# A change to a kernel

A Trainium2 kernel in raw Bass. Each change is traced through the code before it is run; then its result is given, and at the end why.

## The inputs

From the reference program:

~~~python
D_MODEL = 1024
BATCH = 1
SEQ = 256
DEPTH = 1
D_MIX = D_MODEL
N_MIXERS = 4
GROUP_W = D_MIX // N_MIXERS
HEAD_DIM = 64
N_HEADS_GROUP = GROUP_W // HEAD_DIM
QK_SCALE = HEAD_DIM ** -0.5
POOL_WINDOWS = (2, 4, 8, 16)
POOL_CH = GROUP_W // len(POOL_WINDOWS)
MAX_WINDOW = 16
RWKV_DECAY_LORA = 64
RWKV_A_LORA = 64
RWKV_GATE_LORA = 128
RWKV_COLS = 3 * GROUP_W + RWKV_DECAY_LORA + RWKV_A_LORA + RWKV_GATE_LORA
RWKV_GN_EPS = 64e-5
GLA_GATE_LORA = 16
GLA_GATE_TAU = 16.0
GLA_COLS = 4 * GROUP_W + GLA_GATE_LORA
CHUNK = 64
D_IN = GROUP_W + 4 * GROUP_W + RWKV_COLS + GLA_COLS
D_FF = 2816
NORM_EPS = 1e-6
GATE_FLOOR = 1e-30
DEPTH_2 = 2
GRID_W = 64
NA_HEADS = 16
NA_HEAD_DIM = D_MODEL // NA_HEADS
NA_WIN_H = 8
NA_WIN_W = 16
MLA_HEADS = 16
MLA_Q_LORA = D_MODEL // 4
MLA_KV_LORA = D_MODEL // 8
MLA_NOPE = 64
MLA_ROPE = 32
MLA_V = 64
ROPE_THETA = 10000.0
Q_BLOCK = 128
FFN_DIM = 2816
N_EXPERTS = 8
TOP_K = 2
EXPERT_DIM = 1792
_drawn_inputs = setup_inputs
def setup_inputs(seed=0):
    out = dict(first_inputs(seed))
    for name, value in second_inputs(seed + 1).items():
        if name != "x":
            out[name + "_2"] = value
    return out
def setup_inputs(seed=0):
    import zlib
    import numpy as np
    out = dict(_drawn_inputs(seed))
    spreads = {}
    factors = {'pool_b': 6.183,
     'rwkv_k_k': 3.78,
     'rwkv_ln_b': 8.0,
     'na_rpb_2': 4.934,
     'mla_q_norm_2': 8.0,
     'mla_kv_norm_2': 8.0,
     'final_norm_2': 5.563}
    for name, (base, spread) in spreads.items():
        noise = np.random.default_rng([zlib.crc32(name.encode()), seed]).standard_normal(out[name].shape)
        drawn = base * np.exp(spread * noise) if base else spread * noise
        out[name] = __import__('jax').numpy.asarray(drawn.astype(out[name].dtype))
    for name, factor in factors.items():
        out[name] = (out[name] * factor).astype(out[name].dtype)
    return out
~~~

## The kernel

This version passes the check below. Parts that the changes do not touch are left out, as marked.

~~~python
from itertools import zip_longest
from contextlib import ExitStack
import numpy as np
import concourse.bass as bass
from concourse import mybir
F32 = mybir.dt.float32
F32R = mybir.dt.float32r
BF16 = mybir.dt.bfloat16
U32 = mybir.dt.uint32
ALU = mybir.AluOpType
ACT = mybir.ActivationFunctionType
AX_X = mybir.AxisListType.X
P = 128
T = 256
D = 1024
KT = D // P
NB = T // P
CW = 256
CHUNK = KT * CW
FFN_UNITS = 2816 // CW
EXPERTS = 8
EXPERT_UNITS = 1792 // CW
SLOTS = P
G = 256
GT = G // P
HD = 64
# ... lines 27 to 31 left out
ADA_W = 384
ADA_UNITS = 2 * 6 * D // ADA_W
MODS = 6 * KT
AH = 16
GRID = 64
ROWS = T // GRID
WIN_H, WIN_W = 8, 16
QL, ROPE, QH = 256, 32, 96
EPS = 1e-6
GN_EPS = 64e-5
QK_SCALE = HD ** -0.5
NEG = -1e30
VECTORS = [
# ... lines 45 to 50 left out
NVEC = sum(n for _, n in VECTORS)
# ... lines 52 to 54 left out
def shape_constants():
    s, t = np.arange(P)[:, None], np.arange(P)[None, :]
    main = {"ident": s == t, "ones": np.ones((P, P)), "headsum": s // HD == t // HD}
    same = s // RCHUNK == t // RCHUNK
# ... lines 59 to 66 left out
    w = np.array([2, 4, 8, 16])[(np.arange(GT)[None, :] * 2 + np.arange(P)[:, None] // 64)]
    count = np.minimum(np.arange(T)[None, None, :] + 1, w[:, :, None])
    main["invcount"] = (np.float32(1) / count.astype(np.float32)).reshape(P, GT * T)
    e = np.arange(EXPERTS)
# ... lines 71 to 79 stand in the diff
    ang = np.concatenate([(pos // GRID).astype(np.float32)[:, None] * inv,
                          (pos % GRID).astype(np.float32)[:, None] * inv], axis=-1).astype(np.float32)
    cos, sin = np.ones((P, T)), np.zeros((P, T))
    cos[HD:QH] = np.repeat(np.cos(ang), 2, axis=1).T
    sin[HD:QH] = np.repeat(np.sin(ang), 2, axis=1).T
    turn = np.zeros((P, P))
    for i in range(ROPE // 2):
        a, b = HD + 2 * i, HD + 2 * i + 1
        turn[b, a], turn[a, b] = -1.0, 1.0
# ... lines 89 to 93 left out
    def pack(parts):
        at, where = 0, {}
# ... lines 96 to 98 left out
        return np.ascontiguousarray(np.concatenate([a.astype(np.float32) for a in parts.values()], 1)), where
    return pack(main), pack(attn)
class Lane:
    def __init__(self, sem):
        self.sem, self.n, self.queue, self.seen = sem, 0, [], {}
    def mark(self):
        return (self.sem, self.n)
    def wait(self, *marks):
        for m in marks:
            if m is None:
                continue
            sem, value = m
            if value > 0 and self.seen.get(sem.name, 0) < value:
                self.seen[sem.name] = value
                self.queue.append(lambda e, s=sem, v=value: e.wait_ge(s, v))
    def step(self, make, *after):
        self.wait(*after)
        self.n += 1
        self.queue.append(lambda e: make(e).then_inc(self.sem, 1))
        return self.mark()
    def plain(self, make):
        self.queue.append(make)
# ... lines 121 to 128 left out
def build_program(nc, a, out):
    (_, MAIN), (_, ATT) = shape_constants()
    stack = ExitStack()
    with stack:
        def sb(name, shape, dt=F32, ctx=stack):
            return ctx.enter_context(nc.sbuf_tensor("sb_" + name, shape, dt))
        def sem(name):
            return stack.enter_context(nc.semaphore(name))
        bank = [stack.enter_context(nc.psum_tensor(f"bank{i}", [P, 512], F32)) for i in range(8)]
        pe, act, dve, pool, sp = (Lane(sem("done_" + n)) for n in ("pe", "act", "dve", "pool", "sp"))
        raw = [sb(f"raw{s}", [P, CHUNK]) for s in range(3)]
        whi = [sb(f"whi{s}", [P, CHUNK], F32R) for s in range(3)]
        wlo = [sb(f"wlo{s}", [P, CHUNK], F32R) for s in range(3)]
# ... lines 142 to 155 left out
        cst = sb("cst", [P, sum(n for _, n in MAIN.values())])
        vec = sb("vec", [P, NVEC])
        epss = sb("epss", [P, 2])
        sums = sb("sums", [P, NB, 2])
# ... lines 160 to 162 left out
        def C(name, p0=0, p1=P):
            at, n = MAIN[name]
            return cst[p0:p1, at:at + n]
        def V(name, i=0, p0=0, p1=P):
            return vec[p0:p1, VEC[name] + i:VEC[name] + i + 1]
        ident, ones = C("ident"), C("ones")
        def dma(lane, dst, src, name, *after):
            s = sem("in_" + name)
            lane.wait(*after)
            lane.queue.append(lambda e: e.dma_start(dst, src).then_inc(s, 16))
            return (s, 16)
# ... lines 174 to 176 left out
        def meet():
            release()
            for l in (pe, act, dve, pool):
                l.wait(*scratch_free[0])
            return scratch_free[0]
        s_raw = [sem(f"raw_landed{s}") for s in range(3)]
        s_hi = [sem(f"high_ready{s}") for s in range(3)]
        s_lo = [sem(f"low_ready{s}") for s in range(3)]
        s_used = [sem(f"weights_used{s}") for s in range(3)]
        uses = [0, 0, 0]
        turn = [0]
        split_ahead = []
        for s in range(3):
# ... lines 190 to 203 stand in the diff
        def high(e, s, n):
            e.wait_ge(s_raw[s], 16 * n + 16)
            e.wait_ge(s_used[s], n + 1)
            e.activation(whi[s][:, :], raw[s][:, :], ACT.Copy).then_inc(s_hi[s], 1)
        def low(e, s, n):
            e.wait_ge(s_hi[s], n + 2)
            e.tensor_tensor(wlo[s][:, :], raw[s][:, :], whi[s][:, :], ALU.subtract).then_inc(s_lo[s], 1)
        def fetch(src):
            if split_ahead and src is not None and split_ahead[0][2] is src:
                s, nth, _ = split_ahead.pop(0)
# ... lines 214 to 225 left out
        def ahead(*srcs):
            for src in srcs:
                split_ahead.append((*fetch_now(src), src))
        def product(e, dst, w, x_parts, first, last, skip=False):
# ... lines 230 to 235 left out
        def square_sum(src, tiles, dst, *after):
            marks = []
# ... lines 238 to 245 left out
        def inv_root(dst, src, scale, eps, *after):
            bias = epss[:, 0:1] if eps == EPS else epss[:, 1:2]
            m = act.step(lambda e: e.activation(dst, src, ACT.Sqrt, bias=bias, scale=scale), *after)
            return dve.step(lambda e: e.reciprocal(dst, dst), m)
        def split_xn(m):
            parts = []
# ... lines 252 to 258 left out
        s_acc, s_sum, s_scaled = sem("accumulated"), sem("residual_added"), sem("gate_applied")
        s_sq, s_part, s_root, s_inv, s_diag = (
            sem("x_" + n) for n in ("squared", "sum_started", "root", "inverse_root", "diagonal"))
        s_turned, s_xn, s_high, s_low = (sem("xn_" + n) for n in ("turned", "scaled", "high", "low"))
        s_dummy = sem("root_table")
        tally = {"acc": 0, "sum": 0, "scaled": 0, "stat": 0, "diag": 0, "turned": 0, "xn": 0, "table": 0}
        HALVES = [(b, f) for b in range(NB) for f in range(2)]
# ... lines 266 to 270 left out
        def advance(acc, form, row=None, m_row=None, scale_row=None, m_scale=None, end=False):
# ... lines 272 to 278 left out
            def v_add(e, i):
                b, f = HALVES[i]
                src, dst = bank[i][:, :], halves(x, b, f)
                e.wait_ge(*acc[i])
                if form == "half":
                    e.scalar_tensor_tensor(dst, src, 0.5, dst, ALU.mult, ALU.add).then_inc(s_sum, 1)
                elif form == "plain":
                    e.tensor_tensor(dst, src, dst, ALU.add).then_inc(s_sum, 1)
                else:
                    t = (sq if f else rstd)[:, :, :].rearrange("p k t -> p (k t)")
                    if i == 0:
                        e.wait_ge(*m_row)
                    e.tensor_tensor(t, src, row[:, f * 512:(f + 1) * 512], ALU.mult).then_inc(s_scaled, 1)
                    e.wait_ge(s_scaled, g0 + i + 1)
                    e.tensor_tensor(dst, t, dst, ALU.add).then_inc(s_sum, 1)
            def v_part(e, b):
                e.wait_ge(s_sq, 4 * q0 + 2 * b + 1)
                e.tensor_scalar(part[:, b:b + 1], sums[:, b, 0:1], EPS, None, ALU.add).then_inc(s_part, 1)
# ... lines 297 to 321 left out
            def a_square(e, i):
                b, f = HALVES[i]
                if adds:
                    at = i + 1
                    if scale_row is not None and i == 3:
                        at += 2
                    e.wait_ge(s_sum, s0 + at)
                else:
                    e.wait_ge(*acc[i])
# ... lines 331 to 334 left out
            def a_root(e, b):
                e.wait_ge(s_part, NB * q0 + b + 1)
                e.wait_ge(s_sq, 4 * q0 + 2 * b + 2)
                e.activation(root[:, b:b + 1], sums[:, b, 1:2], ACT.Sqrt, bias=part[:, b:b + 1]).then_inc(s_root, 1)
# ... lines 339 to 345 left out
            dve.plain(dve_part)
            act.plain(act_part)
            at = s0 + adds
            if scale_row is None:
# ... lines 350 to 356 stand in the diff
            def tile(k):
                return bank[k % 4][:, k // 4 * T:(k // 4 + 1) * T]
            def pe_part(e):
                for b in range(NB):
                    e.wait_ge(s_diag, d0 + b + 1)
                    for i in range(4):
                        if b == 0 and i == 2:
                            e.wait_ge(*added[3])
                        for k in (i, i + 4):
                            l = e.matmul(tile(k)[:, b * P:(b + 1) * P], x[:, b, k * P:(k + 1) * P], diag(b),
                                         start=True, stop=True)
                        if b == NB - 1:
# ... lines 369 to 374 stand in the diff
                        e.wait_ge(s_low, x0 + k - 3)
                    kw = {"scale": gain(k)}
                    if shift is not None:
                        kw["bias"] = shift(k)
# ... lines 379 to 384 stand in the diff
                                               ALU.mult, ALU.subtract).then_inc(s_low, 1)
                    else:
                        e.tensor_copy(xhi[:, k, :], xn[:, k, :]).then_inc(s_high, 1)
                        e.wait_ge(s_high, tally_high[0] + k + 1)
                        e.tensor_tensor(xlo[:, k, :], xn[:, k, :], xhi[:, k, :], ALU.subtract).then_inc(s_low, 1)
            tally_high = [tally.get("high", 0)]
            if keep:
                tally["high"] = tally_high[0] + KT
            pe.plain(pe_part)
# ... lines 394 to 407 stand in the diff
            if not rolled:
                with ExitStack() as own:
                    hhi2.append(sb(f"hhi_odd{u0}", [P, 2, T], F32R, ctx=own))
                    hlo2.append(sb(f"hlo_odd{u0}", [P, 2, T], F32R, ctx=own))
            hb = len(hhi2)
            (A_, na, _), (B_, nb, _) = split_ahead
            split_ahead.clear()
# ... lines 415 to 419 left out
            acc = [(s_acc, acc0 + i + 1) for i in range(3)] + [(s_used[A_], na + n + 2)]
# ... lines 421 to 431 left out
            def sp_ada(e, j):
                if ada_first + j:
                    e.wait_ge(s_ada, ada_first + j)
                e.dma_start(ada_raw[:, :, :], a["ada"][ada_first + j]).then_inc(s_ada_raw, 16)
            def a_hhi(e, j):
# ... lines 437 to 439 left out
                e.activation(hbuf(j)[0][:, :, :], h[:, :, :], ACT.Copy).then_inc(s_hhi, 1)
            def a_silu(e, j):
                e.wait_ge(s_used[A_], b0[A_] + j + 2)
# ... lines 443 to 445 left out
            def v_hlo(e, j):
                e.wait_ge(s_hhi, u0 + j + 1)
                hi, lo = hbuf(j)
                e.tensor_tensor(lo[:, :, :], h[:, :, :], hi[:, :, :], ALU.subtract).then_inc(s_hlo, 1)
            def v_mult(e, j):
# ... lines 451 to 456 left out
                else:
                    e.tensor_tensor(h[:, :, :], sil[:, :, :], UP[:, :], ALU.mult).then_inc(s_ctmp, 1)
                    e.wait_ge(s_ctmp, j + 1)
                    e.tensor_tensor(h[:, :, :], h[:, :, :], weight(j), ALU.mult).then_inc(s_mult, 1)
# ... lines 461 to 474 left out
            def p_ada(e, j):
                g = ada_first + j
                e.wait_ge(s_ada, g + 1)
                for i in range(ADA_W // P):
                    at = g * (ADA_W // P) + i
                    l = e.matmul(MODP[:, at:at + 1], ada_acc[:, i * P:(i + 1) * P], ones[:, 0:1], start=True, stop=True)
                l.then_inc(s_adr, 1)
            def p_in(e, j, s, dst, free_sem):
                e.wait_ge(s_lo[s], b0[s] + j + 2)
                if not isinstance(j, int) or u0 + j > 0:
                    e.wait_ge(free_sem, u0 + j)
                for m in range(CW // P):
                    for k in range(KT):
                        l = product(e, dst[:, m * T:(m + 1) * T], wtile(s, k * CW + m * P),
# ... lines 489 to 498 stand in the diff
                                    (xhi[:, k, :], xlo[:, k, :]), k == 0 and m == 0, k == KT - 1, skip=True)
                l.then_inc(s_used[A_], 1)
            def p_down(e, j, s, nth, last=False):
                e.wait_ge(s_lo[s], nth + 2)
                e.wait_ge(s_hlo, u0 + j + 1)
                hi, lo = hbuf(j)
                first = isinstance(j, int) and j == 0
                for k in range(2):
                    for i, (b, f) in enumerate(HALVES):
                        cols = slice(k * D + f * 512, k * D + (f + 1) * 512)
                        ts = slice(b * P, (b + 1) * P)
                        l = product(e, bank[i][:, :], (hi[:, k, ts], lo[:, k, ts]), (whi[s][:, cols], wlo[s][:, cols]),
                                    first and k == 0, last and k == 1)
                        if last and k == 1 and i < 3:
# ... lines 513 to 518 stand in the diff
                load(e, A_, b0[A_] + j + 2, w[j + 2, 0])
                load(e, C_, b0[C_] + j + 1, w[j + 1, 2])
            def act_unit(e, j):
                a_hhi(e, j - 1)
                high(e, B_, b0[B_] + j)
# ... lines 524 to 550 left out
            def sp_ffn(e):
# ... lines 552 to 554 left out
                if has_ada(0):
                    if ada_after is not None:
                        e.wait_ge(*ada_after)
# ... lines 558 to 628 left out
        def linear(chunks, evac, parts, following):
            marks, done, slots = [], [], []
            n = len(chunks)
            def run_first(e, s, dst):
                for k in range(KT):
                    e.wait_ge(*parts[k])
# ... lines 635 to 651 left out
            for c, (src, form) in enumerate(chunks):
                s, nth = fetch(src)
                slots.append(s)
                pe.wait((s_lo[s], nth + 2), marks[c - 3] if c >= 3 else None)
# ... lines 656 to 666 left out
        def project(chunks, parts, following):
# ... lines 668 to 670 left out
            def run(e, s, nth, c):
                e.wait_ge(s_lo[s], nth + 2)
                for kk in range(2):
                    k = 2 * c + kk
                    e.wait_ge(*parts[k])
# ... lines 676 to 688 left out
        s_out = sem("stored")
        def finish(acc, form, row, m_row, final, m_final):
            added = advance(acc, form, row, m_row, final, m_final)
            def sp_finish(e):
                for i, (b, f) in enumerate(HALVES):
                    e.wait_ge(*added[i])
# ... lines 695 to 697 left out
        def fork(flag, m_flag, fits, general):
            lanes = (sp, act, dve, pe, pool)
            for l in lanes:
                l.wait(m_flag)
# ... lines 702 to 724 left out
        def gate_rows(wanted):
# ... lines 726 to 728 left out
            def follow(i):
                n = i // 2
                if i % 2 == 0 and n < len(pieces):
                    layer, part_, dst, f = pieces[n]
                    at = part_ * KT + 4 * f
# ... lines 734 to 741 left out
                if i % 2 == 0 and 0 < n <= len(pieces):
                    _, _, dst, f = pieces[n - 1]
                    kept[n - 1] = act.step(lambda e: e.activation(dst[:, f * 512:(f + 1) * 512], bank[6][:, :],
                                                                  ACT.Copy), summed[n - 1])
            return follow, kept
        env = dict(locals())
        act.plain(root_table)
        tally["table"] += 1
        first = {n: (a[n][0, 0], a[n][0, 1]) for n in ("ffn1", "ffn2", "ffn3", "moe")}
# ... lines 751 to 762 stand in the diff
        acc = token_mixer(env, m)
        m = norm(acc, "plain", lambda k: V("norm_ffn2", k), None, False)
        flat_xn = xn[:, :, :].rearrange("p k t -> p (k t)")
# ... lines 766 to 772 stand in the diff
                                                    vec[:, b:b + MODS], ALU.add), (s_adr, pieces))
            for i in (1, 4):
                sl = mod[:, layer, i * KT:(i + 1) * KT]
                mt = dve.step(lambda e, sl=sl: e.tensor_scalar_add(sl, sl, 1.0), mt)
            act.wait(mt)
            dve.wait(mt)
        def M(layer, i):
            return lambda k: mod[:, layer, i * KT + k:i * KT + k + 1]
# ... lines 781 to 787 stand in the diff
            e.wait_ge(*m[-1])
            e.activation(flat_xn[:, 0:D], spare[:, D:2 * D], ACT.Copy).then_inc(s_kept, 1)
        acc = ffn(a["ffn3"], FFN_UNITS, 2 * FFN_UNITS, ADA_UNITS - 2 * FFN_UNITS, m, chunks["mla_o"][:2],
                  ada_after=(s_kept, 1), prelude=keep_row)
        take_mod(1, ADA_UNITS)
        m = norm(acc, "row", M(1, 1), M(1, 0), True, row=flat_xn[:, 0:D], m_row=(s_kept, 1))
        acc, m_row, m_row2 = latent(env, m)
        m = norm(acc, "row", M(1, 4), M(1, 3), True, row=spare[:, 0:D], m_row=m_row)
        (A_, na, _), (B_, nb, _) = split_ahead
        C_, w_moe = turn[0], a["moe"]
        for s, n, src in ((C_, uses[C_], w_moe[0, 2]), (A_, na + 1, w_moe[1, 0]), (B_, nb + 1, w_moe[1, 1])):
            sp.plain(lambda e, s=s, n=n, src=src: load(e, s, n, src))
        with ExitStack() as ctx:
# ... lines 801 to 806 left out
            def dense():
                for l in (pe, dve):
                    l.wait(mc)
                acc = ffn(a["moe"], EXPERTS * EXPERT_UNITS, 0, 0, m, [], rolled=True, weight=lambda j: (
# ... lines 811 to 813 left out
            def sparse():
                acc = dispatched(env, ctx, comb, pos, taken, mc, row, m_row2)
# ... lines 816 to 824 left out
def token_mixer(env, m_in):
    a, sb, bank, pe, act, dve, pool = (env[n] for n in ("a", "sb", "bank", "pe", "act", "dve", "pool"))
    C, V, ident, ones, dma, meet = (env[n] for n in ("C", "V", "ident", "ones", "dma", "meet"))
    linear, square_sum, inv_root, rstd, y = (env[n] for n in ("linear", "square_sum", "inv_root", "rstd", "xn"))
    with ExitStack() as outer:
# ... lines 830 to 853 left out
        two = lambda z: z.rearrange("p (k t) -> p k t", k=GT)
# ... lines 855 to 877 left out
        for l in (pe, act, dve, pool):
            l.wait(*ready, *w_lora, *w_pool, m_unit, m_zero)
# ... lines 880 to 885 left out
        pool.wait(m_zero)
# ... lines 887 to 894 left out
        def AC(o, i, f, *after, bias=None, scale=None):
            kw = {}
# ... lines 897 to 910 left out
        def gated_attention(bufs, banks, q, k, g, vt, dst, *after):
# ... lines 912 to 942 left out
            def pairs(n):
                w, qz = levels[n], qpad[n % 2]
                lhs, *wait = ready[n]
                for ti in range(GT):
                    bk = bank[b_sc[ti]]
                    for blk in range(NB if w < P else 1):
                        tb = blk if w < P else 1
                        m = MM(bk[:, blk * T:(blk + 1) * T], lhs[:, ti * T + blk * P:ti * T + (blk + 1) * P],
                               qz[:, :, ti, tb * P:(tb + 1) * P], True, True, *wait, copied.get(n - 1))
                read[n] = m
            def collect(n):
                w = levels[n]
                for ti in range(GT):
                    bk = bank[b_sc[ti]]
                    if w < P:
                        mask = (C(f"level{w}") if w else ident).bitcast(U32)
                        mask = mask.rearrange("p (b t) -> p b t", b=1).broadcast_to([P, 2, P])
# ... lines 960 to 1048 left out
        for _ in zip_longest(hgrn(), gla()):
# ... lines 1050 to 1054 left out
        with ExitStack() as c3:
# ... lines 1056 to 1059 left out
            qr = sb("qr", [P, GT, 2, 2, T], ctx=c3)
# ... lines 1061 to 1165 left out
            def tile_stages(ti):
# ... lines 1167 to 1232 left out
                for c in (0, 2, 1):
                    if c == 1:
                        pe.wait(m2)
# ... lines 1236 to 1283 left out
        env["sp"].wait(m_gat, m_win)
        for j, t0 in enumerate((0, 2, 10, 18)):
            m = dve.step(lambda e, j=j, t0=t0: e.tensor_copy(y[:, 2 * j:2 * j + 2, :], p[:, t0:t0 + 2, :]))
        m = env["split_xn"](m)
        env["release"]()
    return env["project"](env["chunks"]["w_out"], m, env["first"]["ffn2"])
# ... lines 1290 to 1296 stand in the diff
    pt = [env["rstd"], sb(f"pt_{tag}", [P, NB, T], ctx=ctx)]
    mx = sb(f"mx_{tag}", [P, AH, 4], ctx=ctx)
    m_exp, m_nrm, m_pv, m_tr, m_out = {}, {}, {}, {}, {}
    m_sread, m_tread = {}, {}
# ... lines 1301 to 1307 stand in the diff
                m1 = dve.step(lambda e, q=q: e.tensor_tensor_reduce(
                    sb_[:, q, :], bk[:, q * T:(q + 1) * T], bias[:, q, i, :], 1.0, -3e38, ALU.add, ALU.max,
                    mx[:, i, q:q + 1]), m, m_tr.get(i - 3))
            src = sb_[:, :, :]
        else:
            src = bk[:, :].rearrange("p (q t) -> p q t", q=NB)
            m1 = dve.step(lambda e: e.reduce_max(mx[:, i, 0:2], src, AX_X), m)
        m1 = dve.step(lambda e: e.tensor_scalar(mx[:, i, 0:2], mx[:, i, 0:2], -scale, None, ALU.mult), m1)
        m_sread[i] = m1
        for q in range(NB):
            m2 = act.step(lambda e, q=q: e.activation(sb_[:, q, :], src[:, q, :], ACT.Exp, bias=mx[:, i, q:q + 1],
                                                      scale=scale, accum_out=mx[:, i, 2 + q:3 + q]),
# ... lines 1320 to 1327 left out
    def transposed(i):
        bk = bank[2 + i % 2]
# ... lines 1330 to 1337 left out
    def weigh(i):
        hp, bk = i % 2 * HD, bank[4 + i // 2 % 2]
# ... lines 1340 to 1348 left out
    for i in range(AH + 2):
        if i < AH:
            softmax(i)
        if 0 <= i - 1 < AH:
            transposed(i - 1)
        if 0 <= i - 2 < AH:
# ... lines 1355 to 1361 stand in the diff
    (_, _), (_, att) = shape_constants()
    with ExitStack() as ctx:
        marks = env["scratch_free"][0]
        q = sb("na_q", [P, 8, T], ctx=ctx)
# ... lines 1366 to 1388 stand in the diff
            if c < 4:
                dst, src = backwards(dst.rearrange("p k (r c) -> p (k r) c", c=GRID)), \
                    src.rearrange("p k (r c) -> p (k r) c", c=GRID)
            return dve.step(lambda e: e.tensor_scalar(dst, src, QK_SCALE if c < 4 else 1.0, None, ALU.mult), m)
# ... lines 1393 to 1396 left out
        m1 = linear([(w, "channels") for w in ch["na_qk"]] + [(w, "tokens") for w in ch["na_v"]],
                    lambda c, b, m: evac_qk(c, b, m) if c < 8 else evac_v(c - 8, b, m), m_in, ch["na_o"][:2])
        meet()
        def scores(i, qb):
            hp = i % 2 * HD
            return q[hp:hp + HD, i // 2, qb * P:(qb + 1) * P], k[hp:hp + HD, i // 2, :]
# ... lines 1403 to 1409 stand in the diff
    return env["project"](ch["na_o"], m, env["first"]["ffn3"]), kept[3]
def latent(env, m_in):
    a, sb, bank, pe, act, dve, pool = (env[n] for n in ("a", "sb", "bank", "pe", "act", "dve", "pool"))
    dma, meet, linear, V, y = (env[n] for n in ("dma", "meet", "linear", "V", "xn"))
    square_sum, inv_root, rstd = (env[n] for n in ("square_sum", "inv_root", "rstd"))
    (_, _), (_, att) = shape_constants()
    with ExitStack() as ctx:
        marks = env["scratch_free"][0]
        lat = sb("lat", [P, 3, T], ctx=ctx)
        kr = sb("kr", [P, T], ctx=ctx)
# ... lines 1420 to 1423 left out
        def A(name, n=None, p0=0, p1=P):
            at, w = att[name]
            return tab[p0:p1, at:at + (n or w)]
        rp = slice(HD, QH)
        with ExitStack() as c1:
            wd = sb("wd", [P, KT, QL + P + ROPE], ctx=c1)
            gd = dma(pool, wd[:, :, :], a["mla_down"], "down", *marks)
            got = [dma(pool, tab[:, :], a["att"], "tab"), dma(pool, wukv[:, :], a["mla_ukv"], "ukv"),
# ... lines 1432 to 1443 left out
        for l in (pe, dve, act, pool):
            l.wait(*got)
# ... lines 1446 to 1460 left out
        m1 = dve.step(lambda e: e.tensor_tensor(kr[rp, :], bank[2][rp, 0:T], A("cos", None, HD, QH), ALU.mult), m)
        m2 = dve.step(lambda e: e.tensor_tensor(k[rp, 0, :], bank[2][rp, T:2 * T], A("sin", None, HD, QH), ALU.mult), m)
        m1 = dve.step(lambda e: e.tensor_tensor(kr[rp, :], kr[rp, :], k[rp, 0, :], ALU.add), m1, m2)
# ... lines 1464 to 1466 left out
        for b in range(NB):
            for hf in range(2):
                bk = bank[4 + hf]
# ... lines 1470 to 1477 left out
        for l in (pe, act, dve):
            l.wait(m_v, m_krot, m_ckv, m_cq)
        pe.wait(*m_pad)
# ... lines 1481 to 1510 left out
        follow, kept = env["gate_rows"]([(1, 2, spare[:, 0:D]), (1, 5, spare[:, 2 * D:3 * D])])
# ... lines 1512 to 1516 left out
def router(env, ctx, m_in):
    a, sb, bank, pe, act, dve, pool = (env[n] for n in ("a", "sb", "bank", "pe", "act", "dve", "pool"))
    dma, meet, C, ident, xn = (env[n] for n in ("dma", "meet", "C", "ident", "xn"))
    E = EXPERTS
    marks = env["scratch_free"][0]
# ... lines 1522 to 1527 left out
    got = dma(pool, wr[:, :, :], a["router"], "router", *marks)
# ... lines 1529 to 1533 left out
    wide = lambda z: z.rearrange("p (b n) -> p b n", n=1).broadcast_to([P, NB, E])
# ... lines 1535 to 1547 left out
        m1 = TT(gt[:, b], other, own, ALU.is_gt, m)
# ... lines 1549 to 1555 left out
    for i in range(E):
        bk = bank[1 + i // 2 % 4]
# ... lines 1558 to 1566 left out
    one = env["ones"][:, 0:1].broadcast_to([P, T])
    m1 = dve.step(lambda e: e.tensor_scalar(taken[:, :, :], comb[:, :, :], 0.0, None, ALU.is_gt), mc)
    for i in range(E):
        m1 = dve.step(lambda e, i=i: e.tensor_tensor_scan(pos[:, i, :], one, taken[:, i, :], 0.0,
                                                          ALU.mult, ALU.add), m1)
    m1 = dve.step(lambda e: e.reduce_max(st[:, 0:1], pos[:, :, T - 1], AX_X), m1)
    m1 = dve.step(lambda e: e.tensor_scalar(st[:, 1:2], st[:, 0:1], float(SLOTS), None, ALU.is_gt), m1)
# ... lines 1574 to 1576 left out
def dispatched(env, ctx, comb, pos, taken, mc, row, m_row):
    a, sb, bank, pe, act, dve, sp = (env[n] for n in ("a", "sb", "bank", "pe", "act", "dve", "sp"))
    sem, ident, x, xn, C = (env[n] for n in ("sem", "ident", "x", "xn", "C"))
    raw, whi, wlo, s_raw, s_hi, s_lo, s_used = (env[n] for n in ("raw", "whi", "wlo", "s_raw", "s_hi",
# ... lines 1581 to 1584 left out
    (A_, na, _), (B_, nb, _) = env["split_ahead"]
    env["split_ahead"].clear()
    C_ = env["turn"][0]
    b0 = {A_: na, B_: nb, C_: env["uses"][C_]}
# ... lines 1589 to 1639 left out
    def low(e, s, n, second):
# ... lines 1641 to 1651 left out
    def p_gate(e, j, which):
        e.wait_ge(s_lo[A_], b0[A_] + j + 2)
        p_half(e, j, A_, GATE, which, range(KT))
    def p_up(e, j, which):
        e.wait_ge(s_lo[B_], b0[B_] + j + 2)
# ... lines 1657 to 1662 left out
    def p_down(e, j, first, last):
        e.wait_ge(s_lo[C_], b0[C_] + j + 2)
        e.wait_ge(n_hlo, j + 1)
        for k in range(2):
            parts = (hhi[:, k * P:(k + 1) * P], hlo[:, k * P:(k + 1) * P])
# ... lines 1668 to 1686 left out
    def a_silu(e, j):
        e.wait_ge(s_used[A_], b0[A_] + j + 2)
        e.activation(sil, GATE[:, 0:CW], ACT.Silu).then_inc(n_silu, 1)
    def a_hhi(e, j):
        e.wait_ge(n_ht, j + 1)
        e.activation(hhi, HT[:, 0:2 * P], ACT.Copy).then_inc(n_hhi, 1)
    def a_slots(e, q, g, which):
        e.wait_ge(n_gath, g + 1)
        e.activation(xg[which][0][:, 4 * q:4 * q + 4, :], bank[5 + q][:, :].rearrange("p (k t) -> p k t", k=4),
                     ACT.Copy).then_inc(n_xhi, 1)
# ... lines 1697 to 1706 left out
    def v_hlo(e, j):
        e.wait_ge(n_hhi, j + 1)
        e.tensor_tensor(hlo, HT[:, 0:2 * P], hhi, ALU.subtract).then_inc(n_hlo, 1)
    def v_slots(e, q, g, which):
        e.wait_ge(n_xhi, g + 1)
        e.tensor_tensor(xg[which][1][:, 4 * q:4 * q + 4, :], bank[5 + q][:, :].rearrange("p (k t) -> p k t", k=4),
                        xg[which][0][:, 4 * q:4 * q + 4, :], ALU.subtract).then_inc(n_xlo, 1)
    def v_add(e, ex):
        e.wait_ge(n_add, 4 * ex + 1)
        for i, (b, f) in enumerate(halves):
            e.wait_ge(n_scat, 4 * ex + i + 1)
            xs = x[:, b, f * 512:(f + 1) * 512]
            e.tensor_tensor(xs, SC[i][:, :], xs, ALU.add).then_inc(n_add, 1)
# ... lines 1720 to 1729 left out
        for i, j, half, u, ex, more in steps(pp, which):
# ... lines 1731 to 1734 left out
        for i, j, half, u, ex, more in steps(pp, which):
# ... lines 1736 to 1746 left out
        for i, j, half, u, ex, more in steps(pp, which):
# ... lines 1748 to 1762 left out
        for i, j, half, u, ex, more in steps(pp, which):
# ... lines 1764 to 1780 left out
    sp.wait(m_x[-1], m_s, *env["scratch_free"][0])
    for s, n, second, kind in ((C_, 1, 1, 2), (A_, 2, 1, 0), (B_, 2, 1, 1), (A_, 3, 0, 0), (B_, 3, 0, 1)):
        sp.plain(lambda e, s=s, n=n, second=second, kind=kind: load(e, s, n, second, kind))
    for q in range(2):
        pe.plain(lambda e, q=q: p_gather(e, 0, q))
        act.plain(lambda e, q=q: a_slots(e, q, q, 0))
        dve.plain(lambda e, q=q: v_slots(e, q, q, 0))
# ... lines 1788 to 1797 left out
        lane.plain(lambda e, body=body: body(e, 0, (0,)))
        for pp in range(EXPERTS // 2 - 1):
            lane.plain(lambda e, pp=pp, body=body: body(e, pp, range(1, PAIR + 1)))
        lane.plain(lambda e, body=body: body(e, EXPERTS // 2 - 1, range(1, PAIR)))
# ... lines 1802 to 1805 left out
def column_chunks(w):
    return w.reshape(KT, P, -1, CW).transpose(2, 1, 0, 3).reshape(-1, P, CHUNK)
def row_chunks(w):
    return w.reshape(-1, 2, P, D).transpose(0, 2, 1, 3).reshape(-1, P, CHUNK)
# ... lines 1810 to 1815 stand in the diff
    tiles = lambda w: w.reshape(-1, P, w.shape[-1]).transpose(1, 0, 2)
    vec = np.concatenate([g[n].reshape(-1, P).T for n, _ in VECTORS], axis=1)
    w_in = g["w_in"][0]
    qkv = g["na_w_qkv_2"][0]
    ada = g["w_ada_2"].reshape(2, KT, P, 6 * D // ADA_W, ADA_W).transpose(0, 3, 2, 1, 4)
    moe_in, moe_out = g["moe_w_gu_2"][0], g["moe_w_down_2"][0]
    return {
# ... lines 1823 to 1826 left out
        "moe": np.concatenate([ffn_chunks(moe_in[e], moe_out[e]) for e in range(EXPERTS)]),
        "ada": ada.reshape(ADA_UNITS, P, KT, ADA_W),
        "w_in": column_chunks(w_in[:, :MIX_TILES * P]), "w_in_ga": tiles(w_in[:, MIX_TILES * P:]),
        "w_out": row_chunks(g["w_out"][0]),
        "rwkv_w2": g["rwkv_w2"][0], "rwkv_a2": g["rwkv_a2"][0], "rwkv_g2": g["rwkv_g2"][0],
# ... lines 1832 to 1838 stand in the diff
    }
def kernel(**inputs):
    import concourse.bacc as bacc
    from concourse.bass_utils import run_bass_kernel_spmd
    nc = bacc.Bacc("TRN2", target_bir_lowering=False, num_devices=1)
    arrays = {"in_" + k: np.ascontiguousarray(v) for k, v in layout(inputs).items()}
# ... lines 1845 to 1849 left out
    got = r.results[0]["out"]
    return np.ascontiguousarray(got.transpose(1, 0, 2).reshape(1, T, D))
~~~

## The check

Each version is built for the chip and then run in the instruction-level simulator with its race detector on. The run must end, and the outputs must be finite and agree with the reference within bounds. A version can fail by a data race, a semaphore race, a deadlock, NaN or inf, wrong values, a read of memory that it has not written, or a refusal by the build. The simulator fills memory that was never written with NaN and refuses most reads of bytes that still belong to an earlier tile.

## Change 1, to the kernel above

~~~diff
--- before.py
+++ after.py
@@ -71,9 +71,10 @@
     main["earlier"] = np.broadcast_to((e[None, :] < e[:, None]).reshape(1, -1), (P, EXPERTS * EXPERTS))
     main["slot"] = s + 1.0
     main["chunkkeep"] = np.broadcast_to((np.arange(T) % RCHUNK != 0)[None, :], (P, T))
-    q, k = GRID - 1 - np.arange(P)[:, None] % GRID, np.arange(GRID)[None, :]
-    first = np.clip(q - WIN_W // 2, 0, GRID - WIN_W)
-    attn = {"window": np.where((k >= first) & (k < first + WIN_W), 0.0, NEG)}
+    j, q = np.arange(P)[:, None] % GRID, np.arange(P)[None, :]
+    k, first = np.arange(T)[None, :] % GRID, np.clip(j - WIN_W // 2, 0, GRID - WIN_W)
+    attn = {"window": np.concatenate([GRID - 1 - q % GRID == j,
+                                      np.where((k >= first) & (k < first + WIN_W), 0.0, NEG)], axis=1)}
     n = ROPE // 4
     inv = (np.float32(10000.0) ** (-np.arange(n, dtype=np.float32) / np.float32(n))).astype(np.float32)
     pos = np.arange(T)
@@ -190,14 +191,14 @@
             pe.plain(lambda e, s=s: e.sem_inc(s_used[s], 1))
             act.plain(lambda e, s=s: e.sem_inc(s_hi[s], 1))
             dve.plain(lambda e, s=s: e.sem_inc(s_lo[s], 1))
-        got_x = [dma(act, x[:, b, :], a["x"][:, b, :], f"x{b}") for b in range(NB)]
-        got_main = dma(act, cst[:, 0:2 * P], a["cst"][:, 0:2 * P], "ident_ones")
-        got_vec = dma(act, vec[:, :], a["vec"], "vec")
+        got_x = [dma(sp, x[:, 0, :], a["x"][:, 0, :], "x0")]
+        got_main = dma(sp, cst[:, 0:2 * P], a["cst"][:, 0:2 * P], "ident_ones")
+        got_x.append(dma(sp, x[:, 1, :], a["x"][:, 1, :], "x1"))
+        got_vec = dma(sp, vec[:, :], a["vec"], "vec")
         m_eps = [pool.step(lambda e, i=i, v=v: e.memset(epss[:, i:i + 1], v)) for i, v in enumerate((EPS, GN_EPS))]
-        for l in (pe, act, dve, pool):
+        act.wait(*m_eps)
+        for l in (pe, dve, pool):
             l.wait(got_main)
-        act.wait(got_vec, *m_eps)
-        dve.wait(got_vec)
         def load(e, s, n, src):
             e.wait_ge(s_lo[s], n + 1)
             e.dma_start(raw[s][:, :], src).then_inc(s_raw[s], 16)
@@ -350,7 +351,7 @@
                 return [(s_sum, s0 + i + 1) for i in range(4)] if adds else acc
             return [(s_sum, v) for v in ((s0 + 4, s0 + 5) if adds else (s0 + 1, s0 + 2))] + \
                    [(s_sum, v) for v in ((s0 + 7, s0 + 8) if adds else (s0 + 3, s0 + 4))]
-        def spread(added, gain, shift, keep):
+        def spread(added, gain, shift, keep, act_at=(), dve_at=()):
             d0, t0, x0 = tally["diag"] - NB, tally["turned"], tally["xn"]
             tally["turned"] += KT // 2
             tally["xn"] += KT
@@ -369,6 +370,8 @@
                             l.then_inc(s_turned, 1)
             def act_part(e):
                 for k in range(KT):
+                    if k % 4 == 0 and act_at:
+                        act_at[k // 4](e)
                     if k < 4:
                         e.wait_ge(s_turned, t0 + k + 1)
                     elif not keep:
@@ -379,6 +382,8 @@
                     e.activation((xn if keep else xhi)[:, k, :], tile(k), ACT.Identity, **kw).then_inc(s_xn, 1)
             def dve_part(e):
                 for k in range(KT):
+                    if k % 4 == 0 and dve_at:
+                        dve_at[k // 4](e)
                     e.wait_ge(s_xn, x0 + k + 1)
                     if not keep:
                         e.scalar_tensor_tensor(xlo[:, k, :], tile(k), gain(k), xhi[:, k, :],
@@ -394,14 +399,15 @@
             act.plain(act_part)
             dve.plain(dve_part)
             return [(s_low, x0 + k + 1) for k in range(KT)]
-        def norm(acc, form, gain, shift, keep, **kw):
-            return spread(advance(acc, form, **kw), gain, shift, keep)
+        def norm(acc, form, gain, shift, keep, act_at=(), dve_at=(), **kw):
+            return spread(advance(acc, form, **kw), gain, shift, keep, act_at, dve_at)
         s_silu, s_mult, s_hhi, s_hlo = sem("silu_done"), sem("mult_done"), sem("h_high"), sem("h_low")
         s_ada_raw, s_ada, s_chain, s_adr = sem("ada_landed"), sem("ada_partial"), sem("ada_chain"), sem("ada_summed")
         s_ctmp = sem("h_before_weighting")
         units_before = [0]
         GATE, UP, MODP = bank[4], bank[5], bank[7]
-        def ffn(w, n, ada_first, ada_n, parts, following, ada_after=None, weight=None, rolled=False, prelude=None):
+        def ffn(w, n, ada_first, ada_n, parts, following, ada_after=None, weight=None, rolled=False, prelude=None, halved=None,
+                also=None):
             u0 = units_before[0]
             units_before[0] += n
             hhi2, hlo2 = [hhi], [hlo]
@@ -489,10 +495,15 @@
                                     (xhi[:, k, :], xlo[:, k, :]), k == 0, k == KT - 1)
                 l.then_inc(s_used[s], 1)
             def p_first(e):
-                e.wait_ge(s_lo[A_], b0[A_] + 2)
+                if halved is None:
+                    e.wait_ge(s_lo[A_], b0[A_] + 2)
+                else:
+                    e.wait_ge(halved, 1)
                 if u0 > 0:
                     e.wait_ge(s_silu, u0)
                 for k in range(KT):
+                    if halved is not None and k == KT // 2:
+                        e.wait_ge(s_lo[A_], b0[A_] + 2)
                     e.wait_ge(*parts[k])
                     for m in range(CW // P):
                         l = product(e, GATE[:, m * T:(m + 1) * T], wtile(A_, k * CW + m * P),
@@ -513,6 +524,8 @@
                             l.then_inc(s_acc, 1)
                 l.then_inc(s_used[s], 1)
             def sp_unit(e, j):
+                if also is not None:
+                    also(e, j)
                 if has_ada(j):
                     sp_ada(e, j)
                 load(e, B_, b0[B_] + j + 1, w[j + 1, 1])
@@ -751,12 +764,39 @@
         chunks = {n: [a[n][c] for c in range(a[n].shape[0])]
                   for n in ("w_in", "w_out", "na_qk", "na_v", "na_o", "mla_o")}
         env |= {"first": first, "chunks": chunks}
-        ahead(*first["ffn1"])
-        m = norm([got_x[b] for b, _ in HALVES], None, lambda k: V("norm_ffn1", k), None, False)
+        w0 = first["ffn1"][0]
+        s_half = [sem("first_half_" + n) for n in ("landed", "high", "low")]
+        HALF = CHUNK // 2
+        turn[0], uses[0] = 1, 1
+        def open_load(e):
+            e.dma_start(raw[0][:, 0:HALF], w0[:, 0:HALF]).then_inc(s_half[0], 16)
+            e.dma_start(raw[0][:, HALF:], w0[:, HALF:]).then_inc(s_raw[0], 16)
+        def open_high(e, i):
+            if i == 0:
+                e.wait_ge(s_half[0], 16)
+                e.activation(whi[0][:, 0:HALF], raw[0][:, 0:HALF], ACT.Copy).then_inc(s_half[1], 1)
+            else:
+                e.wait_ge(s_raw[0], 16)
+                e.activation(whi[0][:, HALF:], raw[0][:, HALF:], ACT.Copy).then_inc(s_hi[0], 1)
+        def open_low(e, i):
+            if i == 0:
+                e.wait_ge(s_half[1], 1)
+                e.tensor_tensor(wlo[0][:, 0:HALF], raw[0][:, 0:HALF], whi[0][:, 0:HALF],
+                                ALU.subtract).then_inc(s_half[2], 1)
+            else:
+                e.wait_ge(s_hi[0], 2)
+                e.tensor_tensor(wlo[0][:, HALF:], raw[0][:, HALF:], whi[0][:, HALF:],
+                                ALU.subtract).then_inc(s_lo[0], 1)
+        sp.plain(open_load)
+        split_ahead.append((0, 0, w0))
+        m = norm([got_x[b] for b, _ in HALVES], None, lambda k: V("norm_ffn1", k), None, False,
+                 act_at=[lambda e: (open_high(e, 0), e.wait_ge(*got_vec)), lambda e: open_high(e, 1)],
+                 dve_at=[lambda e: (open_low(e, 0), e.wait_ge(*got_vec)), lambda e: open_low(e, 1)])
+        ahead(first["ffn1"][1])
         m_cact = act.step(lambda e: e.activation(cact[:, :], vec[:, VEC["c_2"]:VEC["c_2"] + KT], ACT.Silu))
         dve.wait(m_cact)
         got_cst = dma(pool, cst[:, 2 * P:], a["cst"][:, 2 * P:], "cst", m[-1])
-        acc = ffn(a["ffn1"], FFN_UNITS, 0, FFN_UNITS, m, chunks["w_in"][:2])
+        acc = ffn(a["ffn1"], FFN_UNITS, 0, FFN_UNITS, m, chunks["w_in"][:2], halved=s_half[2])
         m = norm(acc, "half", lambda k: V("norm_mix", k), None, True)
         for l in (pe, act, dve, pool):
             l.wait(got_cst)
@@ -766,7 +806,9 @@
         nf = a["rows"][0:1, :]
         m_nf = dma(pool, flat_xn[:, 0:D], bass.AP(tensor=nf.tensor, offset=nf.offset, ap=[[0, P], [1, D]]),
                    "norm_final", m[-1])
-        acc = ffn(a["ffn2"], FFN_UNITS, FFN_UNITS, FFN_UNITS, m, chunks["na_qk"][:2], ada_after=m[-1])
+        early = {}
+        acc = ffn(a["ffn2"], FFN_UNITS, FFN_UNITS, FFN_UNITS, m, chunks["na_qk"][:2], ada_after=m[-1],
+                  also=lambda e, j: early["bias"](e, j))
         def take_mod(layer, pieces):
             b = VEC["b_ada_2"] + layer * MODS
             mt = dve.step(lambda e: e.tensor_tensor(mod[:, layer, :], MODP[:, layer * MODS:(layer + 1) * MODS],
@@ -781,7 +823,7 @@
         take_mod(0, 2 * FFN_UNITS)
         mx = advance(acc, "half", scale_row=flat_xn[:, 0:D], m_scale=m_nf)
         m = norm(mx, None, M(0, 1), M(0, 0), True)
-        acc, m_row = neighbourhood(env, m)
+        acc, m_row = neighbourhood(env, early, m)
         m = norm(acc, "row", M(0, 4), M(0, 3), True, row=spare[:, 0:D], m_row=m_row)
         s_kept = sem("second_gate_kept")
         def keep_row(e, m=m):
@@ -1290,7 +1332,7 @@
 def backwards(ap):
     step, n = ap.ap[-1]
     return bass.AP(tensor=ap.tensor, offset=ap.offset + step * (n - 1), ap=[*ap.ap[:-1], [-step, n]])
-def attend(env, ctx, tag, scores, values, scale, bias, m_ready, follow, order=None):
+def attend(env, ctx, tag, scores, values, scale, bias, m_ready, follow, mask=None, order=None):
     sb, bank, pe, act, dve, pool = (env[n] for n in ("sb", "bank", "pe", "act", "dve", "pool"))
     ident, y = env["ident"], env["xn"]
     s = [env["h"], env["sil"], sb(f"s2_{tag}", [P, NB, T], ctx=ctx)]
@@ -1301,7 +1343,10 @@
     def softmax(i):
         sb_, bk = s[i % 3], bank[i % 2]
         for q in range(NB):
-            m = pe.step(lambda e, q=q: e.matmul(bk[:, q * T:(q + 1) * T], *scores(i, q), start=True, stop=True),
+            if mask is not None:
+                pe.step(lambda e, q=q: e.matmul(bk[:, q * T:(q + 1) * T], *mask(i), start=True, stop=False),
+                        *m_ready, m_sread.get(i - 2))
+            m = pe.step(lambda e, q=q: e.matmul(bk[:, q * T:(q + 1) * T], *scores(i, q), start=mask is None, stop=True),
                         *m_ready, m_sread.get(i - 2))
         if bias is not None:
             for q in range(NB):
@@ -1355,7 +1400,7 @@
             weigh(i - 2)
         follow(i)
     return [m_out[i] for i in range(AH // 2)]
-def neighbourhood(env, m_in):
+def neighbourhood(env, early, m_in):
     a, sb, bank, act, dve, pool = (env[n] for n in ("a", "sb", "bank", "act", "dve", "pool"))
     dma, meet, linear = (env[n] for n in ("dma", "meet", "linear"))
     assert ROWS <= WIN_H
@@ -1366,23 +1411,22 @@
         k = sb("na_k", [P, 8, T], ctx=ctx)
         v = sb("na_v", [P, NB, D], ctx=ctx)
         bias = sb("na_bias", [P, NB, AH, ROWS, GRID], ctx=ctx)
-        win = sb("na_win", [P, GRID], ctx=ctx)
-        rpb = a["rpb"]
-        width = 2 * GRID - 1
-        got = []
-        for qr in range(ROWS):
-            for kr in range(ROWS):
-                src = bass.AP(tensor=rpb.tensor, offset=rpb.offset + (WIN_H - 1 + kr - qr) * width,
-                              ap=[[1, GRID], [(2 * WIN_H - 1) * width, AH], [1, GRID]])
-                got.append(dma(pool, bias[qr % 2 * GRID:(qr % 2 + 1) * GRID, qr // 2, :, kr, :], src,
-                               f"bias{qr}{kr}", *marks))
+        win = sb("na_win", [P, P + T], ctx=ctx)
+        mask = sb("na_mask", [P, P + T], BF16, ctx=ctx)
+        got_bias = env["sem"]("in_bias")
+        def load_bias(e, j):
+            if j == 1:
+                for mark in marks:
+                    e.wait_ge(*mark)
+            if j % 2 and j < 8:
+                q4 = j // 2
+                e.dma_start(bias[:, q4 // 2, q4 % 2 * 8:q4 % 2 * 8 + 8, :, :],
+                            a["na_bias"][:, q4 // 2, q4 % 2 * 8:q4 % 2 * 8 + 8, :, :]).then_inc(got_bias, 16)
+        early["bias"] = load_bias
         at = att["window"][0]
-        got.append(dma(pool, win[:, :], a["att"][:, at:at + GRID], "window", *marks))
-        for b in range(NB):
-            for j in range(AH):
-                m_b = pool.step(lambda e, b=b, j=j: e.tensor_tensor(
-                    bias[:, b, j], bias[:, b, j],
-                    win[:, :].rearrange("p (r c) -> p r c", r=1).broadcast_to([P, ROWS, GRID]), ALU.add), *got)
+        got_win = dma(pool, win[:, :], a["att"][:, at:at + P + T], "window", *marks)
+        m_mask = pool.step(lambda e: e.tensor_copy(mask[:, :], win[:, :]), got_win)
+        m_b = (got_bias, 64)
         def evac_qk(c, b, m):
             dst = (q if c < 4 else k)[:, 2 * (c % 4):2 * (c % 4) + 2, :]
             src = b[:, :].rearrange("p (k t) -> p k t", k=2)
@@ -1403,7 +1447,7 @@
         spare = env["spare"]
         follow, kept = env["gate_rows"]([(0, 2, spare[:, 0:D]), (0, 5, spare[:, D:2 * D])])
         m = attend(env, ctx, "na", scores, lambda i, kb: v[:, kb, i * HD:(i + 1) * HD], 1.0,
-                   bias[:, :, :, :, :].rearrange("p b h r c -> p b h (r c)"), [*m1, m_b], follow,
+                   bias[:, :, :, :, :].rearrange("p b h r c -> p b h (r c)"), [*m1, m_b, m_mask], follow, lambda i: (mask[i % 2 * HD:i % 2 * HD + HD, 0:P], mask[i % 2 * HD:i % 2 * HD + HD, P:P + T]),
                    lambda z: backwards(z.rearrange("p (r c) -> p r c", c=GRID)))
         m = env["split_xn"](m)
         env["release"]()
@@ -1810,6 +1854,16 @@
 def ffn_chunks(w_in, w_out):
     f = w_out.shape[0]
     return np.stack([column_chunks(w_in[:, :f]), column_chunks(w_in[:, f:]), row_chunks(w_out)], axis=1)
+def bias_tiles(rpb):
+    wide = np.pad(rpb, ((0, 0), (0, 0), (GRID - WIN_W, GRID - WIN_W)))
+    q, k = np.arange(P), np.arange(GRID)
+    rows = np.arange(ROWS)
+    qrow = 2 * np.arange(NB)[None, :] + q[:, None] // GRID
+    qcol = GRID - 1 - q % GRID
+    dr = WIN_H - 1 + rows[None, None, :] - qrow[:, :, None]
+    dc = GRID - 1 + k[None, :] - qcol[:, None]
+    got = wide[:, dr[:, :, :, None], dc[:, None, None, :]]
+    return got.transpose(1, 2, 0, 3, 4)
 def layout(inp):
     g = {k: np.asarray(v) for k, v in inp.items()}
     (main, _), (att, _) = shape_constants()
@@ -1832,7 +1886,7 @@
         "gla_w2": g["gla_w2"][0], "pool_w": g["pool_w"][0],
         "na_qk": column_chunks(qkv[:, :2 * D]), "na_v": column_chunks(qkv[:, 2 * D:]),
         "na_o": row_chunks(g["na_w_o_2"][0]),
-        "rpb": np.pad(g["na_rpb_2"][0], ((0, 0), (0, 0), (GRID - WIN_W, GRID - WIN_W))),
+        "na_bias": bias_tiles(g["na_rpb_2"][0]),
         "mla_down": tiles(g["mla_w_down_2"][0]), "mla_uq": tiles(g["mla_w_uq_2"][0]),
         "mla_ukv": g["mla_w_ukv_2"][0], "mla_o": row_chunks(g["mla_w_o_2"][0]),
         "router": tiles(g["moe_w_router_2"][0]),
~~~

### Trace

1. Hunks in order.
- `attn["window"]`: [P,64] becomes [P,P+T], a selector beside a mask.
- Opening DMAs move to `sp`; `act` keeps only `m_eps`; `act` and `dve` lose `got_vec` there.
- `spread`/`norm`: `act_at`, `dve_at` called at k=0 and 4.
- `ffn`: `halved`, `also`; `p_first` waits in two stages; `sp_unit` calls `also`.
- First weight chunk in halves through raw/whi/wlo slot 0 and three `s_half` semaphores.
- ffn2 carries `early["bias"]`.
- `attend`: a mask matmul before each score matmul, banks 0 and 1.
- `neighbourhood`: bias from `na_bias` on sp, semaphore `got_bias`; `win` wider; bf16 `mask`; pool adds removed.
- `layout`: `na_bias` replaces `rpb`.

2. Who still waits for `vec` and `cst`? `pe`, `dve` and `pool` keep `got_main`. The first `gain(k)` reads are in `act_part` and `dve_part`; the k=0 callbacks run `e.wait_ge(*got_vec)` ahead of them on both engines. `m_cact` reads `vec` on act later in that queue. Act meets `cst` after `got_cst`, a DMA that pool issued after waiting for `got_main`. The body of `root_table` is left out; it follows the `m_eps` wait.

3. Does x arrive before use? `got_x` has two marks, x0 and x1, and `[got_x[b] for b, _ in HALVES]` gives four. `a_square` waits `acc[i]`, and PE waits `s_diag`, which descends from the squares. Closed.

4. Slot 0 counts. The start increments leave s_hi, s_lo and s_used at 1. `open_load` puts 16 on `s_half[0]` and 16 on `s_raw[0]`. `open_high(1)` takes s_hi[0] to 2; `open_low(1)` waits `s_hi[0], 2` and takes s_lo[0] to 2. `p_first` has b0=0: it waits `halved`≥1, then at k=4 waits s_lo[0]≥2. Columns for k=0..3 are k*256+m*128, ending at 1023, exactly below HALF=1024. `turn[0], uses[0] = 1, 1` with `split_ahead` entry (0,0,w0) leaves the second chunk for `ahead`, so the pair stays A then B.

5. Can the next load into raw[0] overtake `open_low(0)`? `load` with n=1 waits s_lo[0]≥2, set by `open_low(1)`, which follows `open_low(0)` on VectorE. The Trainium skill's PSUM page gives VectorE a strict FIFO queue, and act's earlier read of that half reached `open_low(0)` through `s_half[1]`. The read precedes the load. PE's view of whi's first half goes act, `s_half[1]`, dve, `s_half[2]`, PE.

6. Is there a cycle among the callbacks? Act at k=0 waits only for DMAs; dve at k=0 waits for act's first half. Act at k=4 waits `s_raw[0]`, then s_low at x0+1, which dve makes from k=0 without act's k=4. Dve at k=4 waits for s_hi[0]=2, which act raises before that s_low wait. All progress.

7. `also=lambda e, j: early["bias"](e, j)` looks up a name assigned later, in `neighbourhood`. `sp_unit` runs when the lane queue is emitted; `Lane.plain` only appends. The dictionary is filled by then. ffn2 is not rolled, so j is an integer. j=1,3,5,7 give q4=0..3: (b0, heads 0-7), (b0, 8-15), (b1, 0-7), (b1, 8-15). Four increments of 16 make 64, as `m_b = (got_bias, 64)` asks; the full total means all landed. The exact range in `sp_ffn` is left out, but 11 units with loads at j+1 and j+2 include 7.

8. Bias bytes written during ffn2: does anything else live there? At j=1 sp waits every mark of `scratch_free[0]` captured on entry, which is the mixer's release. Those precede ffn2, so sp cannot wait on itself. ffn2's `hhi_odd` and `hlo_odd` come from a context closed at once, so later scratch may share their bytes: 2 KiB each, 4 KiB together. In `neighbourhood` q, k and v take 8 KiB each before `bias`, so bias starts 24 KiB in and misses them. `win` and `mask` lie higher still, and the win DMA waits the same marks.

9. Bias values. dr=7+kr-qrow, qrow=2b+p//64, range 4..10. dc=63+c-(63-p%64)=p%64+c, range 0..126 in width 31+96=127. The old source address was (7+kr-qr)*127 plus p plus c: the same. Indexing yields [AH,P,NB,ROWS,GRID], transposed to [P,NB,AH,ROWS,GRID], matching the tile.

10. Mask values. lhsT[j,q]=1 where 63-q%64==j; rhs[j,t]=0 or -1e30. Contracting 64 rows gives out[q,t]=rhs[63-q%64,t], the old reversed-column window repeated over four rows. Rows 64..127 hold the same table because j is taken modulo 64. Could 0 times -1e30 give NaN? It is finite in bf16, so zero results. A masked score is about -1e30 and exp gives 0; in-window the added term is zero.

11. PSUM flags, bank i%2. Mask q=0 `start=True` clears the bank's bits and sets columns 0..255; score q=0 `start=False` adds there. Mask q=1 clears the bits again, but the Trainium skill's PSUM page says data stays, and q=0 needs no further add. Score q=1 then adds onto columns 256..511. Different row tiles of one tiling mode in one bank quadrant would collide; mask and scores both use hp=i%2*64, and a bank keeps its parity, so they share a row tile.

12. Ordering of the new matmul: it waits `*m_ready`, including `m_mask` and `m_b`, and `m_sread.get(i-2)` as the score does. DVE reads `bias` after the score's mark, behind PE's wait for 64. The removed pool adds leave `release` covered through PE's marks.

13. Legality and space. Pool copies fp32 SBUF to bf16 SBUF, and the matmul takes bf16 pairs into fp32 PSUM. win grows 1280 bytes and mask adds 768; latent's `tab`, if sized from the table, grows 1280. The total cannot be formed. The positional order `follow, mask, order` matches the one printed call; the other call is left out.

14. No fault was found. The riskiest new access is the bias DMA into scratch while ffn2 runs; `e.wait_ge(*mark)` at j==1 and the 24 KiB offset close it. Remaining doubt lies in unseen lines such as `root_table` and the space total. A pass is forecast.

Verdict before the run: it passes the check (chance of passing: 82 in 100).

### Result

The version passed the check. It also gave the right result on a Trainium2 chip.

## Why change 1 passed

A near version failed with a data race:

~~~text
PsumBankConflict: PSUM bank conflict (core 0): PE WRITE(bank1) and the earlier PE WRITE(bank1) both use PSUM bank 1, partitions 0-31, and nothing orders them: the earlier instruction is PE instruction #4433 and engine PE is only synchronized with PE instructions through #4428. PSUM collision: two Tensor Engine matmuls from different row tiles (stationary operands at SBUF partitions 0 and 64, tiling mode 64x128) write the same PSUM bank quadrant (partitions 0-127 and 0-127) without ordering. The PE array runs different row tiles of one tiling mode concurrently; on trn2 this is NRT error 1004 (PSUM_COLLISION) at 4 or more fp32 columns per matmul and silently wrong sums at 1-2 columns.
[cut]
~~~

From that version to this one:

~~~diff
--- before.py
+++ after.py
@@ -72,5 +72,5 @@
     main["slot"] = s + 1.0
     main["chunkkeep"] = np.broadcast_to((np.arange(T) % RCHUNK != 0)[None, :], (P, T))
-    j, q = np.arange(P)[:, None], np.arange(P)[None, :]
+    j, q = np.arange(P)[:, None] % GRID, np.arange(P)[None, :]
     k, first = np.arange(T)[None, :] % GRID, np.clip(j - WIN_W // 2, 0, GRID - WIN_W)
     attn = {"window": np.concatenate([GRID - 1 - q % GRID == j,
@@ -1345,5 +1345,5 @@
         for q in range(NB):
             if mask is not None:
-                pe.step(lambda e, q=q: e.matmul(bk[:, q * T:(q + 1) * T], *mask, start=True, stop=False),
+                pe.step(lambda e, q=q: e.matmul(bk[:, q * T:(q + 1) * T], *mask(i), start=True, stop=False),
                         *m_ready, m_sread.get(i - 2))
             m = pe.step(lambda e, q=q: e.matmul(bk[:, q * T:(q + 1) * T], *scores(i, q), start=mask is None, stop=True),
@@ -1412,6 +1412,6 @@
         v = sb("na_v", [P, NB, D], ctx=ctx)
         bias = sb("na_bias", [P, NB, AH, ROWS, GRID], ctx=ctx)
-        win = sb("na_win", [GRID, P + T], ctx=ctx)
-        mask = sb("na_mask", [GRID, P + T], BF16, ctx=ctx)
+        win = sb("na_win", [P, P + T], ctx=ctx)
+        mask = sb("na_mask", [P, P + T], BF16, ctx=ctx)
         got_bias = env["sem"]("in_bias")
         def load_bias(e, j):
@@ -1425,5 +1425,5 @@
         early["bias"] = load_bias
         at = att["window"][0]
-        got_win = dma(pool, win[:, :], a["att"][0:GRID, at:at + P + T], "window", *marks)
+        got_win = dma(pool, win[:, :], a["att"][:, at:at + P + T], "window", *marks)
         m_mask = pool.step(lambda e: e.tensor_copy(mask[:, :], win[:, :]), got_win)
         m_b = (got_bias, 64)
@@ -1448,5 +1448,5 @@
         follow, kept = env["gate_rows"]([(0, 2, spare[:, 0:D]), (0, 5, spare[:, D:2 * D])])
         m = attend(env, ctx, "na", scores, lambda i, kb: v[:, kb, i * HD:(i + 1) * HD], 1.0,
-                   bias[:, :, :, :, :].rearrange("p b h r c -> p b h (r c)"), [*m1, m_b, m_mask], follow, (mask[:, 0:P], mask[:, P:P + T]),
+                   bias[:, :, :, :, :].rearrange("p b h r c -> p b h (r c)"), [*m1, m_b, m_mask], follow, lambda i: (mask[i % 2 * HD:i % 2 * HD + HD, 0:P], mask[i % 2 * HD:i % 2 * HD + HD, P:P + T]),
                    lambda z: backwards(z.rearrange("p (r c) -> p r c", c=GRID)))
         m = env["split_xn"](m)
~~~

The place that could most easily have broken is the pair of matmuls into one bank in `softmax`. The mask matmul (`start=True, stop=False`) and the score matmul write the same columns of `bank[i % 2]`, and no wait stands between them.

Scores for head i use partitions from `hp = i % 2 * HD`, so odd heads use the row tile at 64. The mask is passed as `mask[i % 2 * HD:i % 2 * HD + HD, ...]`, so its stationary operand starts at the same partition. Bank 1 takes only odd i, so every writer there is in one row tile, and TensorE queue order suffices. `np.arange(P)[:, None] % GRID` gives rows 64 to 127 the same table, so the product is unchanged.

The near version kept the mask in `[GRID, P + T]` at partitions 0 to 63 and passed one `*mask` for all heads. For odd heads the mask was at 0 and the scores at 64. The message names that: bank 1, stationary operands at SBUF partitions 0 and 64, and the earlier write is PE instruction #4433 while PE is only synchronized through #4428. The exact pair is likely a mask and an odd head's score.

The deciding rule, in the message and in the Trainium skill's PSUM page, is that different row tiles of one tiling mode must not write one bank quadrant unordered.

The trace in hindsight. The forecast was right, and step 11 decided it: "mask and scores both use hp=i%2*64, and a bank keeps its parity". 

Step 2 rests partly on left-out lines (`root_table`, `advance`), step 7 on `sp_ffn`, and step 12's `release` is left out too. The pass settles, for this build, the doubts about `root_table` and the space total in steps 13 and 14. The chip run gave the right result as well.

To carry over. When a change adds a matmul that accumulates into the bank quadrant of another of the same tiling mode without a wait or an explicit drain, compare the start partitions of the two stationary operands for every head parity: they must be in the same row tile.
